# A change to a kernel

A Trainium2 kernel in raw Bass. Each change is traced through the code before it is run; then its result is given, and at the end why.

## The inputs

From the reference program:

~~~python
D_MODEL = 1024
BATCH = 1
SEQ = 1024
DEPTH = 1
MEM_LEN = 256
EPS = 1e-6
CONV_WIDTH = 3
A_WIDTH = D_MODEL // 2
HEAD_DIM = 64
ATTN_WIDTH = D_MODEL // 2
N_Q_HEADS = ATTN_WIDTH // HEAD_DIM
N_KV_HEADS = N_Q_HEADS // 4
KV_WIDTH = N_KV_HEADS * HEAD_DIM
WINDOW = 128
BLOCK = 128
ROPE_THETA = 500000.0
ROT_DIM = HEAD_DIM // 4
MEM_HEADS = 4
MEM_HEAD_DIM = D_MODEL // 8
MEM_WIDTH = MEM_HEADS * MEM_HEAD_DIM
N_BRANCHES = 3
IN_SIZES = (A_WIDTH, A_WIDTH, A_WIDTH, A_WIDTH,
            ATTN_WIDTH, KV_WIDTH, KV_WIDTH, ATTN_WIDTH,
            MEM_WIDTH, MEM_WIDTH,
            N_BRANCHES * D_MODEL)
IN_WIDTH = sum(IN_SIZES)
kernel_name = "hybrid_gated_conv_swa_memxattn_block"
_drawn_inputs = setup_inputs
def setup_inputs(seed: int = 0) -> dict:
    key = jax.random.key(seed)
    ks = jax.random.split(key, 14)
    f32 = jnp.float32
    nrm = lambda k, shape, fan_in: jax.random.normal(k, shape, f32) * (fan_in ** -0.5)
    gain = lambda k, shape: 1.0 + 0.05 * jax.random.normal(k, shape, f32)
    return {
        "x": jax.random.normal(ks[0], (BATCH, SEQ, D_MODEL), f32),
        "mem": jax.random.normal(ks[1], (BATCH, MEM_LEN, D_MODEL), f32),
        "g_pre": gain(ks[2], (DEPTH, D_MODEL)),
        "w_in": nrm(ks[3], (DEPTH, D_MODEL, IN_WIDTH), D_MODEL),
        "w_conv": nrm(ks[4], (DEPTH, CONV_WIDTH, A_WIDTH), CONV_WIDTH),
        "attn_sink": 0.5 * jax.random.normal(ks[5], (DEPTH, N_Q_HEADS), f32),
        "g_mem": gain(ks[6], (DEPTH, D_MODEL)),
        "w_mem_kv": nrm(ks[7], (DEPTH, D_MODEL, 2 * MEM_WIDTH), D_MODEL),
        "w_up_a": nrm(ks[8], (DEPTH, A_WIDTH, D_MODEL), A_WIDTH),
        "w_up_b": nrm(ks[9], (DEPTH, ATTN_WIDTH, D_MODEL), ATTN_WIDTH),
        "w_up_m": nrm(ks[10], (DEPTH, MEM_WIDTH, D_MODEL), MEM_WIDTH),
        "w_out": nrm(ks[11], (DEPTH, D_MODEL, D_MODEL), D_MODEL),
        "g_post": gain(ks[12], (DEPTH, D_MODEL)),
    }
def setup_inputs(seed=0):
    import zlib
    import numpy as np
    out = dict(_drawn_inputs(seed))
    spreads = {}
    factors = {'attn_sink': 64.0, 'g_mem': 8.0, 'w_up_b': 5.012}
    for name, (base, spread) in spreads.items():
        noise = np.random.default_rng([zlib.crc32(name.encode()), seed]).standard_normal(out[name].shape)
        drawn = base * np.exp(spread * noise) if base else spread * noise
        out[name] = __import__('jax').numpy.asarray(drawn.astype(out[name].dtype))
    for name, factor in factors.items():
        out[name] = (out[name] * factor).astype(out[name].dtype)
    return out
~~~

## The kernel

This version passes the check below. Parts that the changes do not touch are left out, as marked.

~~~python
from contextlib import ExitStack, contextmanager
import numpy as np
import concourse.bass as bass
from concourse import mybir
P = 128
D = 1024
SEQ = 1024
KC = D // P
NB = SEQ // P
HALF = 512
AW = D // 2
AC = AW // P
HEAD = 64
GROUP = 4
HEADS = 8
MEM = 256
MHEADS = 4
WIN = 3 * P
EPS = 1e-6
ROPE_THETA = 500000.0
ROT = HEAD // 4
# ... lines 22 to 26 left out
T_QKV = 0
T_CONV = T_QKV + 2 + AC
T_MA = T_CONV + 4 * AC
T_ZB = T_MA + 2 * KC
T_MQ = T_ZB + AC
T_MEM = T_MQ + AC
T_MB = T_MEM + 2 * MHEADS
T_ZM = T_MB + 2 * KC
# ... lines 35 to 45 stand in the diff
    if not (isinstance(count, int) and count == 0):
        eng.wait_ge(sem, count)
class Chain:
    def __init__(self, eng, sem):
        self.eng, self.sem, self.base, self.inside, self.turn = eng, sem, 0, 0, None
    def link(self, ins):
        self.inside += 1
        ins.then_inc(self.sem, 1)
        at = self.base + self.inside
        if self.turn is not None:
            i, first, per = self.turn
            at = (i - first) * per + at if first else i * per + at
        self.eng.wait_ge(self.sem, at)
    @contextmanager
    def loop(self, first, end, per):
        self.base, self.inside = self.base + self.inside, 0
        with self.eng.Fori(first, end) as i:
            self.turn = (i, first, per)
            yield i
        assert self.inside == per, (self.inside, per)
        self.base, self.inside, self.turn = self.base + per * (end - first), 0, None
def hybrid_layer(nc, x, mem, w8, wup, wmem, wout, g_pre, g_mem, g_post, w_conv, sink,
                 cos, sin, mask, ident_in, out):
    ctx = ExitStack()
    with ctx:
# ... lines 71 to 74 left out
        def sem(name):
            return ctx.enter_context(nc.semaphore(name))
        h_hi = sb("h_hi", [P, KC, SEQ], F32R)
        h_lo = sb("h_lo", [P, KC, SEQ], F32R)
        y_hi = sb("y_hi", [P, AC, SEQ], F32R)
        y_lo = sb("y_lo", [P, AC, SEQ], F32R)
        area_m = sb("area_m", [P, KC * SEQ])
        raw = sb("raw", [P, 2, D])
        w_hi = sb("w_hi", [P, 2, D], F32R)
        w_lo = sb("w_lo", [P, 2, D], F32R)
        area_a = sb("area_a", [P, AREA_A])
        maskb = sb("maskb", [P, 5 * P])
        ident = sb("ident", [P, P])
        gpre = sb("gpre", [P, KC])
        gmem = sb("gmem", [P, KC])
        wconv = sb("wconv", [P, 3, AC])
        sinkb = sb("sinkb", [P, HEADS])
        st = sb("st", [P, 12, 8])
        merged = area_m[:, :].rearrange("p (k s) -> p k s", k=KC)
        qT = area_a[:, Q0:K0].rearrange("p (c s) -> p c s", c=AC)
        kT = area_a[:, K0:K0 + SEQ]
        vtok = area_a[:, V0:V0 + SEQ].rearrange("p (b d) -> p b d", b=NB)
        qz = area_a[:, QZ0:QZ0 + 2 * GROUP * P].rearrange("p (g h q) -> p g h q", g=2, h=GROUP)
        probs = area_a[:, P0:P0 + GROUP * WIN].rearrange("p (h k) -> p h k", h=GROUP)
# ... lines 99 to 107 stand in the diff
        sinb = area_m[:, SIN0:SIN0 + SEQ]
        rot_t = area_m[:, ROT0:ROT0 + SEQ]
        vT = area_m[:, VT0:VT0 + SEQ]
        mkT = area_a[:, MK0:MK0 + MHEADS * MEM].rearrange("p (h m) -> p h m", h=MHEADS)
        mv = area_a[:, MV0:MV0 + 2 * AW].rearrange("p (b d) -> p b d", b=2)
        memx = area_a[:, MX0:MX0 + 2 * D].rearrange("p (b d) -> p b d", b=2)
        mnT = area_a[:, MN0:MN0 + KC * MEM].rearrange("p (k m) -> p k m", k=KC)
        mprobs = area_a[:, MP0:MP0 + MHEADS * MEM].rearrange("p (h m) -> p h m", h=MHEADS)
        mprobsT = area_a[:, MPT0:MPT0 + 2 * MHEADS * P].rearrange("p (b h q) -> p b h q", b=2, h=MHEADS)
        mqz = area_a[:, MQZ0:MQZ0 + MHEADS * P].rearrange("p (h q) -> p h q", h=MHEADS)
        wout_raw = area_a[:, 0:KC * D]
        gpostb = area_a[:, GP0:GP0 + D]
# ... lines 120 to 132 stand in the diff
        wout_landed = [sem(f"wout_landed{n}") for n in range(2)]
        raw_landed = [sem(f"raw_landed{p}") for p in range(2)]
        xres_landed = [sem(f"xres_landed{p}") for p in range(2)]
        stored = [sem(f"stored{p}") for p in range(2)]
        ssq_act = sem("ssq_act")
        var_made, root_made, xs_made = sem("var_made"), sem("root_made"), sem("xs_made")
# ... lines 139 to 144 stand in the diff
        sig_made, y_made, y_hi_made, y_ready = sem("sig_made"), sem("y_made"), sem("y_hi_made"), sem("y_ready")
        q_staged, v_staged = sem("q_staged"), sem("v_staged")
        scored, masked, nm_ready, exped = sem("scored"), sem("masked"), sem("nm_ready"), sem("exped")
        p_ready, turned, pt_act, pt_dve = sem("p_ready"), sem("turned"), sem("pt_act"), sem("pt_dve")
        pv_done, o_taken = sem("pv_done"), sem("o_taken")
        memx_ready, mem_turned, mn_made = sem("memx_ready"), sem("mem_turned"), sem("mn_made")
        mq_staged, mscored, mnm_ready, mexped = sem("mq_staged"), sem("mscored"), sem("mnm_ready"), sem("mexped")
        mp_ready, mturned, merged_done = sem("mp_ready"), sem("mturned"), sem("merged_done")
        wo_hi_made, wo_lo_made = sem("wo_hi_made"), sem("wo_lo_made")
        mb_hi_made, mb_lo_made = sem("mb_hi_made"), sem("mb_lo_made")
        sq_made, out_var, out_root, out_ready = sem("sq_made"), sem("out_var"), sem("out_root"), sem("out_ready")
        act_chain, dve_chain = sem("act_chain"), sem("dve_chain")
        block = ctx.enter_context(nc.Block())
        @block.sync
        def _(sp):
# ... lines 160 to 171 stand in the diff
            with sp.Fori(1, T_MA // 2) as i:
                for p in range(2):
                    sp.wait_ge(lo_made, 2 * i + (p - 1))
                    sp.dma_start(raw[:, p, :], w8[2 * i + p]).then_inc(raw_landed[p], 16)
# ... lines 176 to 227 left out
            for p in range(2):
                sp.wait_ge(stored[p], 16 * (NB // 2))
        @block.gpsimd
        def _(pool):
            def low_part(p, nth):
# ... lines 233 to 283 stand in the diff
                        for b in range(4):
# ... lines 285 to 293 stand in the diff
                for h in range(GROUP):
                    b = h % 2
                    if h < 2:
                        await_count(pe, pt_dve, 2 * i + g)
                        await_count(pe, pt_act, 4 * i + 2 * g)
                        pe.wait_ge(v_made, 2)
                    else:
                        pe.wait_ge(masked, 8 * i + (4 * g + h - 1))
                    pe.matmul(sa[:, b, 0:WIN], qz[:, g, h, :], window, start=True, stop=True).then_inc(scored, 1)
# ... lines 303 to 308 left out
            def values(i, g):
                if g == 0:
                    pe.wait_ge(v_staged, i + 1)
                    await_count(pe, o_taken, i)
                for j in range(3):
                    if j == 1:
                        pe.wait_ge(pt_dve, 2 * i + (g + 1))
                    else:
                        pe.wait_ge(pt_act, 4 * i + (2 * g + 1 + j // 2))
                    mm = pe.matmul(pv[:, :], vwin[:, j, g, :], probsT[:, j, :, :].rearrange("p h q -> p (h q)"),
# ... lines 319 to 358 stand in the diff
                pe.wait_ge(drained[p], t // 2)
                pe.wait_ge(raw_landed[p], 16 * (t // 2 + 1))
                if n < MHEADS:
                    for k in range(KC):
                        mm = pe.matmul(pm[:, p, 0:MEM], raw[:, p, k * P:(k + 1) * P], mnT[:, k, :],
                                       start=(k == 0), stop=(k == KC - 1))
                else:
                    for b in range(2):
                        for k in range(KC):
                            mm = pe.matmul(pm[:, p, b * P:(b + 1) * P], mnT[:, k, b * P:(b + 1) * P],
# ... lines 369 to 374 stand in the diff
                    pe.wait_ge(*((pt_act, i + 4 * NB), (pt_dve, i + 2 * NB))[b])
                    for h in range(2 * b, 2 * b + 2):
# ... lines 377 to 390 stand in the diff
                for h in range(MHEADS):
                    for b in range(2):
# ... lines 393 to 398 stand in the diff
            with pe.Fori(0, KC) as i:
                from_h(i, T_MM)
                pe.wait_ge(y_ready, 3 * AC)
# ... lines 402 to 425 left out
        def _(act):
            def split_next(p, t_half, nth):
                act.wait_ge(raw_landed[p], 16 * t_half + 16)
                nc.scalar.activation(w_hi[:, p, :], raw[:, p, :], ACT.Copy).then_inc(hi_made, 1)
# ... lines 430 to 454 stand in the diff
                act.wait_ge(tile_done, q + 1)
                if q == 1:
                    nc.scalar.copy(vT, pm[:, 1, :]).then_inc(drained[1], 1)
# ... lines 458 to 471 left out
                split_next(p, (q + 2) // 2, q + 3)
                if q == 2:
                    for n in range(2):
# ... lines 475 to 493 stand in the diff
                for h in range(GROUP):
                    ins = nc.scalar.activation(probs[:, h, :], probs[:, h, :], ACT.Exp,
                                               bias=st[:, 3, h:h + 1], accum_out=st[:, 5, h:h + 1])
                ins.then_inc(exped, 1)
            def take_probs(i, g):
                await_count(act, pv_done, 2 * i + g)
                for n, (j, bank) in enumerate(((0, 2), (2, 1))):
                    act.wait_ge(turned, 6 * i + (3 * g + j + 1))
# ... lines 502 to 520 stand in the diff
                act.wait_ge(tile_done, 2 * i + (t0 + q + 1))
                act.wait_ge(y_ready, 2 * i + (n0 + q))
                nc.scalar.activation(sig, pm[:, p, :], ACT.Sigmoid).then_inc(sig_made, 1)
                split_next(p, i + (t0 + q + 2) // 2, 2 * i + (split_index(t0) + q + 3))
                act.wait_ge(y_made, 2 * i + (n0 + q + 1))
                nc.scalar.activation(y_hi[:, 2 * i + q, :], sig, ACT.Copy).then_inc(y_hi_made, 1)
            act.wait_ge(drained[1], T_ZB // 2)
# ... lines 528 to 537 stand in the diff
                if n < MHEADS:
                    nc.scalar.copy(mkT[:, n, :], pm[:, p, 0:MEM]).then_inc(drained[p], 1)
                else:
# ... lines 541 to 577 left out
            def wout_high(half):
                act.wait_ge(wout_landed[half], 16)
                for k in range(KC):
                    n = half * KC + k
                    nc.scalar.activation(wo_hi[:, n * HALF:(n + 1) * HALF], wout_raw[:, n * HALF:(n + 1) * HALF],
                                         ACT.Copy).then_inc(wo_hi_made, 1)
            def merged_high(p, at):
                nc.scalar.activation(mb_hi[:, p * D:(p + 1) * D].rearrange("p (k q) -> p k q", k=KC), at,
# ... lines 586 to 595 stand in the diff
                nc.scalar.activation(tout[:, p, :], pm[:, p, :], ACT.Square,
                                     accum_out=st[:, 6, p:p + 1]).then_inc(sq_made, 1)
                if more:
# ... lines 599 to 609 left out
        def _(dve):
            chain = Chain(dve, dve_chain)
            link = chain.link
            def inv_root(var, root, r, t):
                link(nc.vector.reciprocal(r, root))
                link(nc.vector.tensor_tensor(t, r, r, ALU.mult))
# ... lines 616 to 646 stand in the diff
                                               op1=ALU.subtract).then_inc(h_made, 1)
            dve.wait_ge(rope_landed, 48)
            for n in range(1 + AC):
                dst = kT if n == 0 else qT[:, n - 1, :]
                dve.wait_ge(drained[0 if n == 0 else (n + 1) % 2], 1 if n == 0 else (n + 1) // 2 + 1)
                link(nc.vector.tensor_tensor(dst, q_raw, cosb, ALU.mult))
# ... lines 653 to 672 stand in the diff
                dve.wait_ge(drained[1], 2 * j + (T_CONV // 2 + 2))
                nc.vector.tensor_tensor(sig, conv_t, sig, ALU.mult).then_inc(y_made, 1)
                dve.wait_ge(y_hi_made, j + 1)
# ... lines 676 to 681 stand in the diff
            link(nc.vector.memset(vwin[:, :, 1, 0:HEAD], 0.0))
            def stage_q(at):
                link(nc.vector.tensor_copy(qz[0:HEAD, 0, :, :], qT[0:HEAD, :, at]))
                nc.vector.tensor_copy(qz[HEAD:P, 1, :, :], qT[HEAD:P, :, at]).then_inc(q_staged, 1)
            def softmax_head(i, g, mask_at):
                for h in range(GROUP):
                    dve.wait_ge(scored, 8 * i + (4 * g + h + 1))
                    nc.vector.memset(st[:, 11, GROUP * g + h:GROUP * g + h + 1], 0.0)
                    nc.vector.tensor_tensor_reduce(
                        out=probs[:, h, :], in0=sa[:, h % 2, 0:WIN], in1=maskb[:, mask_at:mask_at + WIN],
                        scale=float(HEAD) ** -0.5, scalar=-3.0e38, op0=ALU.add, op1=ALU.max,
                        accum_out=st[:, 0, h:h + 1]).then_inc(masked, 1)
                dve.wait_ge(masked, 8 * i + (4 * g + 4))
                sinks = sinkb[:, GROUP * g:GROUP * g + GROUP]
                link(nc.vector.tensor_tensor(st[:, 1, 0:4], st[:, 0, 0:4], sinks, ALU.max))
                link(nc.vector.tensor_scalar(st[:, 3, 0:4], st[:, 1, 0:4], -1.0, None, ALU.mult))
                nc.vector.tensor_tensor(st[:, 4, 0:4], sinks, st[:, 3, 0:4], ALU.add).then_inc(nm_ready, 1)
            def softmax_tail(i, g):
# ... lines 700 to 702 left out
                for h in range(GROUP):
                    ins = nc.vector.tensor_scalar(probs[:, h, :], probs[:, h, :], st[:, 6, h:h + 1], None, ALU.mult)
                ins.then_inc(p_ready, 1)
            def take_probs(i, g):
                dve.wait_ge(turned, 6 * i + (3 * g + 2))
                await_count(dve, pv_done, 2 * i + g)
                nc.vector.tensor_copy(probsT[:, 1, :, :],
                                      sa[:, 0, :].rearrange("p (h q) -> p h q", h=GROUP)).then_inc(pt_dve, 1)
            def take_output(i, at):
# ... lines 712 to 718 stand in the diff
                nc.vector.tensor_copy(vwin[:, :, 1, HEAD:P], vtok[:, window, HEAD:P]).then_inc(v_staged, 1)
                softmax_tail(i, 0)
                take_probs(i, 0)
                softmax_head(i, 1, mask_at)
# ... lines 723 to 738 stand in the diff
            def gated(i, q, t0, n0):
                p = q
# ... lines 741 to 743 left out
                at = bass.ds(2 * i + q, 1)
                nc.vector.tensor_tensor(sig, qT[:, at, :], sig, ALU.mult).then_inc(y_made, 1)
                dve.wait_ge(y_hi_made, 2 * i + (n0 + q + 1))
                nc.vector.tensor_tensor(y_lo[:, at, :], sig, y_hi[:, at, :].bitcast(F32),
                                        ALU.subtract).then_inc(y_ready, 1)
                dve.wait_ge(y_ready, 2 * i + (n0 + q + 1))
# ... lines 750 to 779 stand in the diff
                dve.wait_ge(tile_done, 2 * i + (t0 + 2))
                dve.wait_ge(drained[0], i + (t0 // 2 + 1))
                nc.vector.tensor_tensor(sig, sig, pm[:, 1, :], ALU.mult).then_inc(drained[1], 1)
                dve.wait_ge(drained[1], i + (t0 // 2 + 1))
                at = i if isinstance(i, int) else bass.ds(i, 1)
                nc.vector.tensor_tensor(merged[:, at, :], merged[:, at, :], sig, ALU.add).then_inc(merged_done, 1)
# ... lines 786 to 825 left out
            def merged_low(p, at, b1):
                dve.wait_ge(mb_hi_made, b1)
                nc.vector.tensor_tensor(mb_lo[:, p * D:(p + 1) * D].rearrange("p (k q) -> p k q", k=KC), at,
# ... lines 829 to 836 stand in the diff
            def out_block(i, p, more):
                dve.wait_ge(sq_made, 2 * i + (p + 1))
                var, root, r, t = (st[:, n, p:p + 1] for n in (7, 8, 9, 10))
# ... lines 840 to 860 left out
    half = ROT // 2
# ... lines 862 to 872 left out
    return cos, sin, strip, np.eye(P, dtype=np.float32)
# ... lines 874 to 877 left out
    pair = np.concatenate([np.r_[c * HEAD:(c + 1) * HEAD, (c + GROUP) * HEAD:(c + GROUP + 1) * HEAD]
                           for c in range(AC)])
    start = np.cumsum([0, AW, AW, AW, AW, AW, P, P, AW, AW, AW])
    a_b, a_c, a_x, a_z, b_q, b_k, b_v, b_z, m_q, m_z, gates = start
    cols = [np.arange(b_k, b_k + P), np.arange(b_v, b_v + P), b_q + pair]
# ... lines 883 to 887 left out
    w8 = _units(np, w_in[:, np.concatenate(cols)], np.arange(w_in.shape[1] // P))
# ... lines 889 to 905 left out
    ins = [nc.dram_tensor(f"in_{n}", a.shape, F32, kind="ExternalInput").ap() for n, a in arrays.items()]
# ... lines 907 to 910 left out
~~~

## The check

Each version is built for the chip and then run in the instruction-level simulator with its race detector on. The run must end, and the outputs must be finite and agree with the reference within bounds. A version can fail by a data race, a semaphore race, a deadlock, NaN or inf, wrong values, a read of memory that it has not written, or a refusal by the build. The simulator fills memory that was never written with NaN and refuses most reads of bytes that still belong to an earlier tile.

## Change 1, to the kernel above

~~~diff
--- before.py
+++ after.py
@@ -35,11 +35,11 @@
 T_MM = T_ZM + AC
 T_OUT = T_MM + 2 * KC
 Q0, K0, V0, QZ0, P0, PT0, VW0, SIG0, AREA_A = 0, 4096, 5120, 6144, 7168, 8704, 10240, 11008, 12032
-CS0, CU0, TA0 = 6144, 7168, 8200
 MK0, MV0, MX0, MN0 = 4096, 5120, 6144, 8192
 MP0, MPT0, MQZ0 = 6144, 7168, 10240
 GP0, TO0 = 8192, 9216
 QRAW0, SWAP0, COS0, SIN0, ROT0, VT0 = 0, 1024, 2048, 3072, 4096, 5120
+CU0, CS0, TA0 = 2048, 6144, 7168
 def split_index(t):
     return t if t < T_MEM else t - 2 * MHEADS
 def await_count(eng, sem, count):
@@ -99,9 +99,9 @@
         probsT = area_a[:, PT0:PT0 + 3 * GROUP * P].rearrange("p (j h q) -> p j h q", j=3, h=GROUP)
         vwin = area_a[:, VW0:VW0 + 3 * 2 * P].rearrange("p (j g d) -> p j g d", j=3, g=2)
         sig = area_a[:, SIG0:SIG0 + SEQ]
-        conv_c = area_a[:, CS0:CS0 + SEQ]
-        conv_cu = area_a[:, CU0:CU0 + SEQ + 2]
-        conv_t = area_a[:, TA0:TA0 + SEQ]
+        conv_c = area_m[:, CS0:CS0 + SEQ]
+        conv_cu = area_m[:, CU0:CU0 + SEQ + 2]
+        conv_t = area_m[:, TA0:TA0 + SEQ]
         q_raw = area_m[:, QRAW0:QRAW0 + SEQ]
         q_swap = area_m[:, SWAP0:SWAP0 + SEQ]
         cosb = area_m[:, COS0:COS0 + SEQ]
@@ -120,13 +120,15 @@
         tout = area_a[:, TO0:TO0 + 2 * D].rearrange("p (b d) -> p b d", b=2)
         wo_hi = h_hi[:, :, :].rearrange("p k s -> p (k s)")
         wo_lo = h_lo[:, :, :].rearrange("p k s -> p (k s)")
-        mb_hi = y_hi[:, :, :].rearrange("p c s -> p (c s)")
-        mb_lo = y_lo[:, :, :].rearrange("p c s -> p (c s)")
+        mb_hi = w_hi[:, :, :].rearrange("p b d -> p (b d)")
+        mb_lo = w_lo[:, :, :].rearrange("p b d -> p (b d)")
         pm = psum("pm", [P, 2, SEQ])
         sa = psum("sa", [P, 3, HALF])
         pv = psum("pv", [P, HALF])
         x_landed = [sem(f"x_landed{b}") for b in range(NB)]
+        ident_landed = sem("ident_landed")
         small_landed = sem("small_landed")
+        st_cleared = sem("st_cleared")
         rope_landed = sem("rope_landed")
         mem_landed = sem("mem_landed")
         gpost_landed = sem("gpost_landed")
@@ -139,6 +141,7 @@
         x_turned, h_hi_made, h_made = sem("x_turned"), sem("h_hi_made"), sem("h_made")
         hi_made, lo_made = sem("hi_made"), sem("lo_made")
         tile_done = sem("tile_done")
+        up_half_done = sem("up_half_done")
         drained = [sem(f"drained{p}") for p in range(2)]
         swapped, roped = sem("swapped"), sem("roped")
         v_turned, v_made = sem("v_turned"), sem("v_made")
@@ -160,12 +163,13 @@
             for b in range(NB):
                 sp.dma_start(area_m[:, b * D:(b + 1) * D], x[b * P:(b + 1) * P, :]).then_inc(x_landed[b], 16)
                 if b == 1:
-                    for dst, src in ((ident[:, :], ident_in), (gpre[:, :], g_pre), (gmem[:, :], g_mem),
-                                     (wconv[:, :, :], w_conv), (sinkb[:, :], sink), (maskb[:, :], mask)):
-                        sp.dma_start(dst, src).then_inc(small_landed, 16)
-                if b == 3:
-                    for p in range(2):
-                        sp.dma_start(raw[:, p, :], w8[p]).then_inc(raw_landed[p], 16)
+                    sp.dma_start(ident[:, :], ident_in).then_inc(ident_landed, 16)
+                    sp.dma_start(gpre[:, :], g_pre).then_inc(ident_landed, 16)
+                if b == 5:
+                    sp.dma_start(raw[:, 0, :], w8[0]).then_inc(raw_landed[0], 16)
+            sp.dma_start(raw[:, 1, :], w8[1]).then_inc(raw_landed[1], 16)
+            for dst, src in ((gmem[:, :], g_mem), (wconv[:, :, :], w_conv), (sinkb[:, :], sink), (maskb[:, :], mask)):
+                sp.dma_start(dst, src).then_inc(small_landed, 16)
             sp.wait_ge(x_turned, 8)
             sp.dma_start(cosb, cos).then_inc(rope_landed, 16)
             sp.dma_start(sinb, sin).then_inc(rope_landed, 16)
@@ -233,51 +237,62 @@
                 pool.wait_ge(hi_made, nth)
                 nc.gpsimd.tensor_tensor(w_lo[:, p, :], raw[:, p, :], w_hi[:, p, :].bitcast(F32),
                                         ALU.subtract).then_inc(lo_made, 1)
+            low_part(0, 1)
             pool.wait_ge(x_turned, 8)
             nc.gpsimd.memset(q_swap, 0.0).then_inc(rope_landed, 16)
-            with pool.Fori(0, split_index(T_OUT) // 2) as i:
+            low_part(1, 2)
+            with pool.Fori(1, split_index(T_OUT) // 2) as i:
                 for p in range(2):
                     low_part(p, 2 * i + (p + 1))
         @block.tensor
         def _(pe):
-            def product(t_half, p, chunks, src_hi, src_lo, nth, ready=None):
-                await_count(pe, drained[p], t_half)
-                pe.wait_ge(hi_made, nth)
-                pe.wait_ge(lo_made, nth)
-                for half in range(2):
+            def product(t_half, p, chunks, src_hi, src_lo, nth, first=0, last=None, ready=None):
+                last = 2 * chunks if last is None else last
+                if first == 0:
+                    await_count(pe, drained[p], t_half)
+                for step in range(first, last):
+                    half, k = divmod(step, chunks)
                     if ready is not None:
-                        ready(half)
+                        ready(step)
+                    if step == 0:
+                        pe.wait_ge(hi_made, nth)
+                        pe.wait_ge(lo_made, nth)
                     cols = slice(half * HALF, (half + 1) * HALF)
-                    for k in range(chunks):
-                        hi, lo = w_hi[:, p, k * P:(k + 1) * P], w_lo[:, p, k * P:(k + 1) * P]
-                        pe.matmul(pm[:, p, cols], hi, src_hi[:, k, cols], start=(k == 0), stop=False)
-                        pe.matmul(pm[:, p, cols], hi, src_lo[:, k, cols], start=False, stop=False)
-                        mm = pe.matmul(pm[:, p, cols], lo, src_hi[:, k, cols], start=False,
-                                       stop=(k == chunks - 1))
-                mm.then_inc(tile_done, 1)
-            def from_h(i, t0, q=0, ready=None):
-                at = (t0 + q) // 2 + i
-                product(at, q % 2, KC, h_hi, h_lo, 2 * i + (split_index(t0) + q + 1), ready)
-            def from_y(i, t0):
-                product(t0 // 2 + i, 1, AC, y_hi, y_lo, 2 * i + (split_index(t0) + 2))
-            pe.wait_ge(small_landed, 96)
+                    hi, lo = w_hi[:, p, k * P:(k + 1) * P], w_lo[:, p, k * P:(k + 1) * P]
+                    pe.matmul(pm[:, p, cols], hi, src_hi[:, k, cols], start=(k == 0), stop=False)
+                    pe.matmul(pm[:, p, cols], hi, src_lo[:, k, cols], start=False, stop=False)
+                    mm = pe.matmul(pm[:, p, cols], lo, src_hi[:, k, cols], start=False, stop=(k == chunks - 1))
+                    if step == 2 * chunks - 1:
+                        mm.then_inc(tile_done, 1)
+                    elif k == chunks - 1 and chunks == AC:
+                        mm.then_inc(up_half_done, 1)
+            def from_h(i, t0, q=0, first=0, last=None, ready=None):
+                product((t0 + q) // 2 + i, q % 2, KC, h_hi, h_lo, 2 * i + (split_index(t0) + q + 1),
+                        first, last, ready)
+            def from_y(i, t0, first=0, last=None):
+                product(t0 // 2 + i, 1, AC, y_hi, y_lo, 2 * i + (split_index(t0) + 2), first, last)
             spare = [sa[:, 0, :], sa[:, 1, :], sa[:, 2, :], pv[:, :]]
-            for n in range(2 * KC):
+            def turn_x(n):
                 half, k = divmod(n, KC)
                 if k == 0:
-                    pe.wait_ge(xs_made, half + 1)
+                    pe.wait_ge(xs_made, 2 * half + 2)
                 if n >= 4:
                     pe.wait_ge(h_made, n - 3)
                 for b in range(4):
                     src = area_m[:, (4 * half + b) * D + k * P:(4 * half + b) * D + (k + 1) * P]
                     mm = pe.transpose(spare[n % 4][:, b * P:(b + 1) * P], src, ident[:, :])
                 mm.then_inc(x_turned, 1)
+            def turn_then_wait(step):
+                if step % KC == 0:
+                    for n in range(step, step + 4):
+                        turn_x(n)
+                elif step % KC <= 4:
+                    turn_x(step + 3)
+                pe.wait_ge(h_made, step + 1)
+            pe.wait_ge(ident_landed, 32)
             for q in range(2 + AC):
                 p = q % 2
-                if q < 2:
-                    pe.wait_ge(hi_made, q + 1)
-                ready = (lambda half: pe.wait_ge(h_made, KC * (half + 1))) if q == 0 else None
-                from_h(0, T_QKV, q, ready)
+                from_h(0, T_QKV, q, ready=turn_then_wait if q == 0 else None)
                 if q == 2:
                     pe.wait_ge(drained[1], 1)
                     for n in range(2):
@@ -285,9 +300,11 @@
                             mm = pe.transpose(sa[:, n, b * P:(b + 1) * P],
                                               vT[:, (4 * n + b) * P:(4 * n + b + 1) * P], ident[:, :])
                         mm.then_inc(v_turned, 1)
-            with pe.Fori(0, AC) as j:
+            def conv_tile(j, q):
+                product(2 * j + (T_CONV + q) // 2, q % 2, KC, h_hi, h_lo, 4 * j + (T_CONV + q + 1))
+            with pe.Fori(0, AC - 1) as j:
                 for q in range(4):
-                    product(2 * j + (T_CONV + q) // 2, q % 2, KC, h_hi, h_lo, 4 * j + (T_CONV + q + 1))
+                    conv_tile(j, q)
             def scores(i, g, window):
                 if g == 0:
                     pe.wait_ge(q_staged, i + 1)
@@ -319,40 +336,43 @@
                                    start=(g == 0 and j == 0), stop=(g == 1 and j == 2))
                 mm.then_inc(pv_done, 1)
             def merge_a(i, window, first=False):
-                def attention_head():
+                if not first:
                     scores(i, 0, window)
-                    if not first:
-                        values(i - 1, 1)
-                if not first:
-                    attention_head()
-                from_h(i, T_MA)
-                if first:
-                    attention_head()
+                    values(i - 1, 1)
+                from_h(i, T_MA, 0, 0, 10)
                 turn_probs(i, 0)
+                from_h(i, T_MA, 0, 10, 12)
                 scores(i, 1, window)
                 values(i, 0)
+                from_h(i, T_MA, 0, 12)
                 if first:
                     pe.wait_ge(y_ready, AC)
-                from_y(i, T_MA)
+                from_y(i, T_MA, 0, 6)
                 turn_probs(i, 1)
+                from_y(i, T_MA, 6)
+            for q in range(3):
+                conv_tile(AC - 1, q)
+            scores(0, 0, kT[:, 0:WIN])
+            conv_tile(AC - 1, 3)
             merge_a(0, kT[:, 0:WIN], first=True)
             with pe.Fori(1, NB - 1) as i:
                 merge_a(i, kT[:, bass.ds((i - 1) * P, WIN)])
             merge_a(NB - 1, kT[:, SEQ - WIN:SEQ])
             values(NB - 1, 1)
-            with pe.Fori(0, AC) as i:
+            with pe.Fori(0, AC // 2) as i:
                 for q in range(2):
                     from_h(i, T_ZB, q)
-            pe.wait_ge(memx_ready, 1)
-            for n in range(4):
-                if n >= 2:
-                    pe.wait_ge(mn_made, n - 1)
-                for kk in range(2):
-                    for b in range(2):
-                        k = 2 * n + kk
-                        mm = pe.transpose(sa[:, n % 2, kk * MEM + b * P:kk * MEM + (b + 1) * P],
-                                          memx[:, b, k * P:(k + 1) * P], ident[:, :])
-                mm.then_inc(mem_turned, 1)
+            for q in range(AC):
+                from_h(0, T_MQ, q)
+                if q == 1:
+                    pe.wait_ge(memx_ready, 1)
+                    for n in range(4):
+                        for kk in range(2):
+                            for b in range(2):
+                                k = 2 * n + kk
+                                mm = pe.transpose(spare[n][:, kk * MEM + b * P:kk * MEM + (b + 1) * P],
+                                                  memx[:, b, k * P:(k + 1) * P], ident[:, :])
+                        mm.then_inc(mem_turned, 1)
             pe.wait_ge(mn_made, 4)
             for n in range(2 * MHEADS):
                 p, t = n % 2, T_MEM + n
@@ -369,6 +389,7 @@
                                            raw[:, p, k * P:(k + 1) * P], start=(k == 0), stop=(k == KC - 1))
                 mm.then_inc(tile_done, 1)
             with pe.Fori(0, KC) as i:
+                from_h(i, T_MB, 0, 0, 3)
                 pe.wait_ge(mq_staged, i + 1)
                 pe.wait_ge(drained[1], (T_MEM + 8) // 2)
                 for b in range(2):
@@ -377,14 +398,14 @@
                         mm = pe.matmul(sa[:, b, (h % 2) * MEM:(h % 2 + 1) * MEM], mqz[:, h, :], mkT[:, h, :],
                                        start=True, stop=True)
                     mm.then_inc(mscored, 1)
-                from_h(i, T_MB)
+                from_h(i, T_MB, 0, 3)
                 pe.wait_ge(mp_ready, i + 1)
                 for b in range(2):
                     for h in range(MHEADS):
                         mm = pe.transpose(sa[:, b, h * P:(h + 1) * P], mprobs[:, h, b * P:(b + 1) * P], ident[:, :])
                     mm.then_inc(mturned, 1)
                 pe.wait_ge(y_ready, 2 * AC)
-                from_y(i, T_MB)
+                from_y(i, T_MB, 0, 6)
                 pe.wait_ge(pt_act, i + (4 * NB + 1))
                 pe.wait_ge(pt_dve, i + (2 * NB + 1))
                 pe.wait_ge(o_taken, i + NB)
@@ -393,6 +414,7 @@
                         mm = pe.matmul(pv[:, h * P:(h + 1) * P], mv[:, b, h * P:(h + 1) * P], mprobsT[:, b, h, :],
                                        start=(b == 0), stop=(b == 1))
                 mm.then_inc(pv_done, 1)
+                from_y(i, T_MB, 6)
             with pe.Fori(0, AC // 2) as i:
                 for q in range(2):
                     from_h(i, T_ZM, q)
@@ -430,25 +452,41 @@
             def after_tile(t0, per, i, p):
                 act.wait_ge(tile_done, per * i + (t0 + 1))
                 split_next(p, (per // 2) * i + (t0 + 2) // 2, per * i + (split_index(t0) + 3))
-            for b in range(0, NB, 2):
-                act.wait_ge(x_landed[b], 16)
-                nc.scalar.activation(area_a[:, (b // 2) * D:(b // 2 + 1) * D], area_m[:, b * D:(b + 1) * D],
-                                     ACT.Square, accum_out=st[:, 0, b:b + 1]).then_inc(ssq_act, 1)
-                if b % 4 == 2:
-                    half = b // 4
-                    if half == 0:
-                        split_next(0, 0, 1)
-                        split_next(1, 0, 2)
-                    act.wait_ge(var_made, half + 1)
-                    nc.scalar.activation(st[:, 2, 4 * half:4 * half + 4], st[:, 1, 4 * half:4 * half + 4],
-                                         ACT.Sqrt).then_inc(root_made, 1)
-            act.wait_ge(small_landed, 96)
-            for n in range(2 * KC):
+            act.wait_ge(st_cleared, 1)
+            nc.scalar.activation(st[:, 11, 0:1], st[:, 10, 0:1], ACT.Sqrt)
+            def high_of_h(n):
                 half, k = divmod(n, KC)
                 bank = [sa[:, 0, :], sa[:, 1, :], sa[:, 2, :], pv[:, :]][n % 4]
                 act.wait_ge(x_turned, n + 1)
                 nc.scalar.activation(h_hi[:, k, half * HALF:(half + 1) * HALF], bank, ACT.Identity,
                                      scale=gpre[:, k:k + 1]).then_inc(h_hi_made, 1)
+            def square_sum(b):
+                act.wait_ge(x_landed[b], 16)
+                nc.scalar.activation(area_a[:, b * D:(b + 1) * D], area_m[:, b * D:(b + 1) * D],
+                                     ACT.Square, accum_out=st[:, 0, b:b + 1]).then_inc(ssq_act, 1)
+            def roots(pair):
+                cols = slice(2 * pair, 2 * pair + 2)
+                act.wait_ge(var_made, pair + 1)
+                nc.scalar.activation(st[:, 2, cols], st[:, 1, cols], ACT.Sqrt).then_inc(root_made, 1)
+            for b in range(5):
+                square_sum(b)
+                if b in (1, 3):
+                    roots(b // 2)
+            act.wait_ge(ident_landed, 32)
+            high_of_h(0)
+            square_sum(5)
+            for n in (1, 2):
+                high_of_h(n)
+            roots(2)
+            split_next(0, 0, 1)
+            for n in range(3, KC):
+                high_of_h(n)
+            for b in (6, 7):
+                square_sum(b)
+            roots(3)
+            split_next(1, 0, 2)
+            for n in range(KC, 2 * KC):
+                high_of_h(n)
             act.wait_ge(h_made, 2 * KC)
             for q in range(2 + AC):
                 p = q % 2
@@ -475,19 +513,23 @@
                         act.wait_ge(v_turned, n + 1)
                         nc.scalar.copy(vtok[:, 4 * n:4 * n + 4, :],
                                        sa[:, n, :].rearrange("p (b d) -> p b d", b=4)).then_inc(v_made, 1)
-            with act.Fori(0, AC) as j:
+            def conv_tiles(j):
                 act.wait_ge(tile_done, 4 * j + (T_CONV + 1))
                 act.wait_ge(drained[1], 2 * j + T_CONV // 2)
                 nc.scalar.copy(conv_c, pm[:, 0, :]).then_inc(drained[0], 1)
                 split_next(0, 2 * j + (T_CONV + 2) // 2, 4 * j + (T_CONV + 3))
                 after_tile(T_CONV + 1, 4, j, 1)
                 after_tile(T_CONV + 2, 4, j, 0)
+            def conv_z(j):
                 act.wait_ge(tile_done, 4 * j + (T_CONV + 4))
                 act.wait_ge(drained[1], 2 * j + (T_CONV // 2 + 1))
                 nc.scalar.activation(sig, pm[:, 1, :], ACT.Sigmoid).then_inc(sig_made, 1)
                 split_next(1, 2 * j + (T_CONV + 5) // 2, 4 * j + (T_CONV + 6))
                 act.wait_ge(y_made, j + 1)
                 nc.scalar.activation(y_hi[:, j, :], sig, ACT.Copy).then_inc(y_hi_made, 1)
+            with act.Fori(0, AC - 1) as j:
+                conv_tiles(j)
+                conv_z(j)
             def exps(i, g):
                 act.wait_ge(nm_ready, 2 * i + (g + 1))
                 nc.scalar.activation(st[:, 4, 4:8], st[:, 4, 0:4], ACT.Exp)
@@ -502,19 +544,22 @@
                     nc.scalar.copy(probsT[:, j, :, :],
                                    sa[:, bank, :].rearrange("p (h q) -> p h q", h=GROUP)).then_inc(pt_act, 1)
             def merge_a(i):
-                exps(i, 0)
+                take_probs(i, 0)
+                exps(i, 1)
                 act.wait_ge(tile_done, 2 * i + (T_MA + 1))
                 act.wait_ge(drained[1], i + T_MA // 2)
                 nc.scalar.activation(sig, pm[:, 0, :], ACT.Sigmoid).then_inc(drained[0], 1)
                 split_next(0, i + (T_MA + 2) // 2, 2 * i + (T_MA + 3))
-                take_probs(i, 0)
-                exps(i, 1)
+                take_probs(i, 1)
                 act.wait_ge(tile_done, 2 * i + (T_MA + 2))
                 split_next(1, i + (T_MA + 2) // 2, 2 * i + (T_MA + 4))
-                take_probs(i, 1)
+            conv_tiles(AC - 1)
+            exps(0, 0)
+            conv_z(AC - 1)
             act.wait_ge(y_ready, AC)
             merge_a(0)
             with act.Fori(1, NB) as i:
+                exps(i, 0)
                 merge_a(i)
             def gated(i, q, t0, n0):
                 p = q
@@ -528,10 +573,10 @@
             with act.Fori(0, AC // 2) as i:
                 for q in range(2):
                     gated(i, q, T_ZB, AC)
+            act.wait_ge(var_made, 5)
+            nc.scalar.activation(st[:, 2, 0:2], st[:, 1, 0:2], ACT.Sqrt).then_inc(root_made, 1)
             for q in range(2):
                 after_tile(T_MQ + q, 2, 0, q)
-            act.wait_ge(var_made, 3)
-            nc.scalar.activation(st[:, 2, 0:2], st[:, 1, 0:2], ACT.Sqrt).then_inc(root_made, 1)
             for n in range(2 * MHEADS):
                 p, t = n % 2, T_MEM + n
                 act.wait_ge(tile_done, t + 1)
@@ -586,10 +631,10 @@
                                      ACT.Copy).then_inc(mb_hi_made, 1)
             wout_high(0)
             act.wait_ge(merged_done, 2 * KC)
-            for b in range(2):
-                merged_high(b, merged[:, :, b * P:(b + 1) * P])
-                if b == 0:
-                    wout_high(1)
+            merged_high(0, merged[:, :, 0:P])
+            wout_high(1)
+            act.wait_ge(tile_done, T_OUT)
+            merged_high(1, merged[:, :, P:2 * P])
             def out_block(i, p, more):
                 act.wait_ge(tile_done, 2 * i + (T_OUT + p + 1))
                 await_count(act, stored[p], 16 * i)
@@ -616,31 +661,31 @@
                 link(nc.vector.tensor_tensor(t, t, var, ALU.mult))
                 link(nc.vector.tensor_scalar(t, t, -0.5, 1.5, ALU.mult, ALU.add))
                 link(nc.vector.tensor_tensor(r, r, t, ALU.mult))
-            for half in range(2):
-                for b in (4 * half + 1, 4 * half + 3):
-                    dve.wait_ge(x_landed[b], 16)
-                    link(nc.vector.tensor_tensor_reduce(
-                        out=area_a[:, (4 + b // 2) * D:(5 + b // 2) * D], in0=area_m[:, b * D:(b + 1) * D],
-                        in1=area_m[:, b * D:(b + 1) * D], scale=1.0, scalar=0.0, op0=ALU.mult, op1=ALU.add,
-                        accum_out=st[:, 0, b:b + 1]))
-                dve.wait_ge(ssq_act, 2 * half + 2)
-                cols = slice(4 * half, 4 * half + 4)
+            nc.vector.memset(st[:, :, :], 0.0).then_inc(st_cleared, 1)
+            dve.wait_ge(st_cleared, 1)
+            def scale_pair(pair):
+                cols = slice(2 * pair, 2 * pair + 2)
+                dve.wait_ge(ssq_act, 2 * pair + 2)
                 nc.vector.tensor_scalar(st[:, 1, cols], st[:, 0, cols], 1.0 / D, EPS, ALU.mult,
                                         ALU.add).then_inc(var_made, 1)
-                dve.wait_ge(var_made, half + 1)
-                dve.wait_ge(root_made, half + 1)
+                dve.wait_ge(var_made, pair + 1)
+                dve.wait_ge(root_made, pair + 1)
                 inv_root(st[:, 1, cols], st[:, 2, cols], st[:, 9, cols], st[:, 10, cols])
-                for b in range(4 * half, 4 * half + 4):
-                    if b % 2 == 0:
-                        dve.wait_ge(x_landed[b], 16)
+                for b in range(2 * pair, 2 * pair + 2):
                     ins = nc.vector.tensor_scalar(area_m[:, b * D:(b + 1) * D], area_m[:, b * D:(b + 1) * D],
                                                   st[:, 9, b:b + 1], None, ALU.mult)
                 ins.then_inc(xs_made, 1)
-            dve.wait_ge(small_landed, 96)
+            scale_pair(0)
+            scale_pair(1)
+            dve.wait_ge(ident_landed, 32)
             for n in range(2 * KC):
                 half, k = divmod(n, KC)
                 cols = slice(half * HALF, (half + 1) * HALF)
                 bank = [sa[:, 0, :], sa[:, 1, :], sa[:, 2, :], pv[:, :]][n % 4]
+                if n == 3:
+                    scale_pair(2)
+                if n == KC:
+                    scale_pair(3)
                 dve.wait_ge(h_hi_made, n + 1)
                 nc.vector.scalar_tensor_tensor(out=h_lo[:, k, cols], in0=bank, scalar=gpre[:, k:k + 1],
                                                in1=h_hi[:, k, cols].bitcast(F32), op0=ALU.mult,
@@ -653,20 +698,24 @@
                 dve.wait_ge(swapped, 64 * (n + 1))
                 link(nc.vector.tensor_tensor(rot_t, q_swap, sinb, ALU.mult))
                 nc.vector.tensor_tensor(dst, dst, rot_t, ALU.add).then_inc(roped, 1)
+            dve.wait_ge(small_landed, 64)
             nc.vector.memset(conv_cu[:, 0:1], 0.0)
             link(nc.vector.memset(conv_cu[:, SEQ + 1:SEQ + 2], 0.0))
-            with chain.loop(0, AC, 3) as j:
+            def tap_weight(j, tap):
+                return wconv[:, tap, j:j + 1] if isinstance(j, int) else wconv[:, tap, bass.ds(j, 1)]
+            def conv_tiles(j):
                 dve.wait_ge(tile_done, 4 * j + (T_CONV + 2))
                 dve.wait_ge(drained[0], 2 * j + (T_CONV // 2 + 1))
                 nc.vector.tensor_tensor(conv_cu[:, 1:SEQ + 1], pm[:, 1, :], conv_c, ALU.mult).then_inc(drained[1], 1)
                 dve.wait_ge(drained[1], 2 * j + (T_CONV // 2 + 1))
-                link(nc.vector.tensor_scalar(conv_t, conv_cu[:, 0:SEQ], wconv[:, 0, bass.ds(j, 1)], None, ALU.mult))
+                link(nc.vector.tensor_scalar(conv_t, conv_cu[:, 0:SEQ], tap_weight(j, 0), None, ALU.mult))
                 for tap in (1, 2):
                     link(nc.vector.scalar_tensor_tensor(out=conv_t, in0=conv_cu[:, tap:tap + SEQ],
-                                                        scalar=wconv[:, tap, bass.ds(j, 1)], in1=conv_t,
+                                                        scalar=tap_weight(j, tap), in1=conv_t,
                                                         op0=ALU.mult, op1=ALU.add))
                 dve.wait_ge(tile_done, 4 * j + (T_CONV + 3))
                 nc.vector.tensor_tensor(conv_t, pm[:, 0, :], conv_t, ALU.mult).then_inc(drained[0], 1)
+            def conv_z(j):
                 dve.wait_ge(sig_made, j + 1)
                 dve.wait_ge(drained[0], 2 * j + (T_CONV // 2 + 2))
                 nc.vector.tensor_tensor(sig, pm[:, 1, :], sig, ALU.mult).then_inc(drained[1], 1)
@@ -676,6 +725,9 @@
                 nc.vector.tensor_tensor(y_lo[:, j, :], sig, y_hi[:, j, :].bitcast(F32),
                                         ALU.subtract).then_inc(y_ready, 1)
                 dve.wait_ge(y_ready, j + 1)
+            with chain.loop(0, AC - 1, 3) as j:
+                conv_tiles(j)
+                conv_z(j)
             nc.vector.memset(qz[HEAD:P, 0, :, :], 0.0)
             nc.vector.memset(qz[0:HEAD, 1, :, :], 0.0)
             nc.vector.memset(vwin[:, :, 0, HEAD:P], 0.0)
@@ -712,7 +764,6 @@
                 dve.wait_ge(pv_done, 2 * i + 2)
                 nc.vector.tensor_copy(qT[:, :, at], pv[:, :].rearrange("p (c q) -> p c q", c=AC)).then_inc(o_taken, 1)
             def merge_a(i, window, mask_at, before, after):
-                softmax_head(i, 0, mask_at)
                 if before is not None:
                     take_output(i - 1, before)
                 link(nc.vector.tensor_copy(vwin[:, :, 0, 0:HEAD], vtok[:, window, 0:HEAD]))
@@ -723,16 +774,22 @@
                 softmax_tail(i, 1)
                 if after is not None:
                     stage_q(after)
+                take_probs(i, 1)
                 dve.wait_ge(tile_done, 2 * i + (T_MA + 2))
                 dve.wait_ge(drained[0], i + (T_MA // 2 + 1))
                 at = i if isinstance(i, int) else bass.ds(i, 1)
                 nc.vector.tensor_tensor(merged[:, at, :], sig, pm[:, 1, :], ALU.mult).then_inc(drained[1], 1)
-                take_probs(i, 1)
             LINKS_A = 10
+            dve.wait_ge(v_made, 2)
             stage_q(slice(0, P))
+            conv_tiles(AC - 1)
+            softmax_head(0, 0, 2 * P)
+            conv_z(AC - 1)
             merge_a(0, slice(0, 3), 2 * P, None, slice(P, 2 * P))
             with chain.loop(1, NB - 1, LINKS_A) as i:
+                softmax_head(i, 0, P)
                 merge_a(i, bass.ds(i - 1, 3), P, bass.ds((i - 1) * P, P), bass.ds((i + 1) * P, P))
+            softmax_head(NB - 1, 0, 0)
             merge_a(NB - 1, slice(NB - 3, NB), 0, slice((NB - 2) * P, (NB - 1) * P), None)
             take_output(NB - 1, slice((NB - 1) * P, SEQ))
             dve.wait_ge(o_taken, NB)
@@ -750,30 +807,34 @@
             with dve.Fori(0, AC // 2) as i:
                 for q in range(2):
                     gated(i, q, T_ZB, AC)
-            with dve.Fori(0, AC // 2) as i:
-                for q in range(2):
-                    dve.wait_ge(tile_done, 2 * i + (T_MQ + q + 1))
-                    nc.vector.tensor_copy(qT[:, bass.ds(2 * i + q, 1), :], pm[:, q, :]).then_inc(drained[q], 1)
-                    dve.wait_ge(drained[q], i + ((T_MQ + q) // 2 + 1))
             dve.wait_ge(mem_landed, 32)
             for b in range(2):
                 link(nc.vector.tensor_tensor_reduce(out=mnT[:, 4 * b:4 * b + 4, :], in0=memx[:, b, :],
                                                     in1=memx[:, b, :], scale=1.0, scalar=0.0, op0=ALU.mult,
                                                     op1=ALU.add, accum_out=st[:, 0, b:b + 1]))
             nc.vector.tensor_scalar(st[:, 1, 0:2], st[:, 0, 0:2], 1.0 / D, EPS, ALU.mult, ALU.add).then_inc(var_made, 1)
-            dve.wait_ge(var_made, 3)
-            dve.wait_ge(root_made, 3)
+            dve.wait_ge(var_made, 5)
+            dve.wait_ge(root_made, 5)
             inv_root(st[:, 1, 0:2], st[:, 2, 0:2], st[:, 9, 0:2], st[:, 10, 0:2])
             for b in range(2):
                 ins = nc.vector.tensor_scalar(memx[:, b, :], memx[:, b, :], st[:, 9, b:b + 1], None, ALU.mult)
             ins.then_inc(memx_ready, 1)
+            def take_mq(q):
+                dve.wait_ge(tile_done, T_MQ + q + 1)
+                nc.vector.tensor_copy(qT[:, q, :], pm[:, q % 2, :]).then_inc(drained[q % 2], 1)
+            take_mq(0)
+            take_mq(1)
             for n in range(4):
                 dve.wait_ge(mem_turned, n + 1)
                 for kk in range(2):
                     k = 2 * n + kk
-                    ins = nc.vector.tensor_scalar(mnT[:, k, :], sa[:, n % 2, kk * MEM:(kk + 1) * MEM],
+                    ins = nc.vector.tensor_scalar(mnT[:, k, :], [sa[:, 0, :], sa[:, 1, :], sa[:, 2, :], pv[:, :]][n][:, kk * MEM:(kk + 1) * MEM],
                                                   gmem[:, k:k + 1], None, ALU.mult)
                 ins.then_inc(mn_made, 1)
+            take_mq(2)
+            take_mq(3)
+            for p in range(2):
+                dve.wait_ge(drained[p], T_MEM // 2)
             def stage_mq(at):
                 nc.vector.tensor_copy(mqz, qT[:, :, at]).then_inc(mq_staged, 1)
             def merge_in(i, t0, n0):
@@ -829,8 +890,20 @@
                                         mb_hi[:, p * D:(p + 1) * D].bitcast(F32).rearrange("p (k q) -> p k q", k=KC),
                                         ALU.subtract).then_inc(mb_lo_made, 1)
             wout_low(0)
-            merge_in(KC - 1, T_MM, KC)
-            merged_low(0, merged[:, :, 0:P], 1)
+            dve.wait_ge(drained[0], T_OUT // 2)
+            for half in range(2):
+                cols = slice(half * HALF, (half + 1) * HALF)
+                if half == 0:
+                    dve.wait_ge(up_half_done, 3 * KC)
+                    link(nc.vector.tensor_tensor(sig[:, cols], sig[:, cols], pm[:, 1, cols], ALU.mult))
+                else:
+                    dve.wait_ge(tile_done, T_OUT)
+                    nc.vector.tensor_tensor(sig[:, cols], sig[:, cols], pm[:, 1, cols], ALU.mult).then_inc(drained[1], 1)
+                    dve.wait_ge(drained[1], T_OUT // 2)
+                nc.vector.tensor_tensor(merged[:, KC - 1, cols], merged[:, KC - 1, cols], sig[:, cols],
+                                        ALU.add).then_inc(merged_done, 1)
+                if half == 0:
+                    merged_low(0, merged[:, :, 0:P], 1)
             wout_low(1)
             merged_low(1, merged[:, :, P:2 * P], 2)
             dve.wait_ge(gpost_landed, 16)
~~~

### Trace

1. The hunks in order.
- Offsets: conv_cu, conv_c and conv_t move from `area_a` to `area_m` at 2048, 6144 and 7168.
- `mb_hi`/`mb_lo` move from y to `w_hi`/`w_lo`.
- New semaphores: `ident_landed`, `st_cleared`, `up_half_done`.
- SP: the small loads are split over two counts and the raw loads come later.
- Pool: the first two `low_part` calls are peeled.
- PE: `product` works in steps; x transposes interleave with tile 0; the last conv tile is peeled around `scores(0, 0)`; the merge_a, MQ, memory and MB phases are re-cut.
- ACT: it takes all eight square sums; conv and merge_a are reordered; the memory root moves up; `merged_high(1)` gains a wait.
- DVE: scaling goes by pairs; the last conv is peeled; memory normalisation precedes MQ; the last merge is split in halves.

2. Conv buffers. `area_m` has 8192 columns. conv_cu covers 2048..3073, conv_c 6144..7167, conv_t 7168..8191, so all fit. conv_cu overlaps cosb and two columns of sinb. Could rope still read them? Both reads are inside `link(...)` on DVE, which waits before the memsets of conv_cu. conv_c replaces x block 6, and ACT has passed `act.wait_ge(h_made, 2 * KC)`, which follows every x transpose. vT at 5120..6143 is untouched. The merged rows over these columns are first written in merge_a, after conv ends.

3. Start of ACT and DVE. DVE clears `st`, and ACT waits `st_cleared` before reading st[10] and writing st[11]. `inv_root` rewrites st[10] after root_made 1, which follows that read on the FIFO queue. For pair 0, squares 0 and 1 give ssq_act 2, then var_made 1, then root_made 1. Pair 1 uses 4, 2, 2. The in-place scaling follows the ACT reads through ssq_act, and ACT itself waited `x_landed[b]`, so the dropped DVE waits are covered.

4. Could pair 2 or pair 3 deadlock? DVE calls `scale_pair(2)` at n=3, after h_hi_made 3. ACT has done squares 0..5 and high_of_h 0..2 before `roots(2)`, so ssq_act 6 holds and var_made 3 arrives. Pair 3 comes at n=8, after h_hi_made 8; ACT does squares 6 and 7 and then `roots(3)`. Both pairs meet.

5. PE tile 0.
- Step 0 transposes 0..3 (xs_made 2), waits h_made 1, then waits hi_made 1 and lo_made 1. ACT reaches `split_next(0, 0, 1)` after high 2 and roots(2), which need only x_turned 3. Pool does `low_part(0, 1)` first.
- Step 1 turns 4 (needs h_made 1); step 4 turns 7 (needs h_made 4).
- Step 8 turns 8..11 with xs_made 4, n=11 needing h_made 8, already met at step 7.
- Step 12 turns 15; step 15 waits h_made 16.
- Pool's x_turned 8 comes from step 4 and its `low_part(1, 2)` precedes tile 1. The loop then starts at count 3.
- Each spare bank is rewritten only after the h_made of its old content. pm lies in other banks.

6. Small loads. ident and gpre are awaited as 32 by PE, ACT and DVE. The other four total 64, awaited by DVE before `wconv`. sinkb, maskb and gmem are read by DVE later. No printed ACT line reads those four.

7. Peeled conv tile. PE runs tiles 18, 19, 20, scores(0,0), then tile 21. DVE does stage_q, conv_tiles(3), softmax_head, conv_z(3). ACT does conv_tiles(3), exps(0,0), conv_z(3). Is there a cycle? conv_tiles needs tile_done 21, which precedes scores. scores h=2 needs masked 1, which needs only DVE past conv_tiles. exps needs nm_ready 1 from the head. Tile 21 needs drained[1] 10, from the conv_cu product. conv_z gets sig_made 4 after exps. No cycle appears. qz and probs no longer overlap conv data; that was the old conv_cu range. The loop keeps three links per trip, as `assert self.inside == per` demands, and the peeled links use plain counts.

8. merge_a.
- The order of scores, values and turn_probs on PE is unchanged; only product steps move between them.
- For i=0: from_h needs drained[0] 11 (conv_tiles(3)); from_y needs drained[1] 11 and hi_made 24 (conv_z(3)).
- For general i, turn_probs(i,1) now precedes tile_done 2i+24. ACT correspondingly runs take_probs(i,1) before that wait, and DVE puts take_probs(i,1) before its tile wait.
- scores(i,1) wants pt_act 4i+2, from take_probs(i,0), which comes before ACT's tile_done wait.
- sig is overwritten after `drained[1], i + T_MA // 2`, DVE's read in the previous trip. At i=7 the same counts hold.
- Accumulation groups stay in pm while the interleaved work uses sa and pv.
- The DVE loop still holds softmax_head plus merge_a, so the ten links are unchanged.

9. Memory phase. The four transposes go to sa 0..2 and pv without a wait between them. Could pv still be read? memx_ready is raised by DVE after `dve.wait_ge(o_taken, NB)`, and the ACT reads of sa were awaited by values(7,1). var_made and root_made become 5, matching four pairs plus one. ACT waits var_made 5 before its MQ splits; PE tiles 42 and 43 need units split during ZB, so they run. Tile 44 needs drained[0] 22 from take_mq(0), which DVE does before the mnT copies. Tiles 44 and 45 raise both counts to 23, which the T_MEM products and DVE await. The SP lines that load memx are left out, so its position in the stream cannot be checked.

10. MB. from_h steps 0..2 now precede the memory scores, and from_y steps 6..7 follow the value products. `tile_done` of from_y therefore follows pt_act, pt_dve and o_taken. If ACT or DVE awaited that tile before copying mprobsT, a cycle would form. Those lines are left out. In the old PE order mturned already precedes from_y, which allows the copies first. Nothing printed shows a cycle.

11. The tail. `k == chunks - 1 and chunks == AC` fires once per printed from_y (MA and MB, eight each). The T_MM call is left out; eight there make 24 = 3*KC. Half 0 is read in pm bank 2 while PE writes bank 3, and `product` changes bank at step 4. merged_done 16 is raised by half 0, enough for columns 0..255. merged_high(0) overwrites w_hi[0], last read by tile 88, which PE completed before up_half_done 24. w_hi[1] is read by tile 89, and ACT waits `tile_done, T_OUT`. The low parts follow the high ones through mb_hi_made. Size 2*D fits. Blocks from 4 on read the second half of merged; mb_lo_made 2 comes from DVE after that add, though the PE lines that await it are unseen.

12. Weighing. No printed line gives a fault. The riskiest new access is mb_hi in `w_hi[:, 1, :]`, closed by `act.wait_ge(tile_done, T_OUT)`. The remaining risk is a deadlock through the unseen SP, ACT and DVE lines of steps 9 and 10. The forecast is a pass.

Verdict before the run: it passes the check (chance of passing: 79 in 100).

### Result

The version passed the check.

## Why change 1 passed

A near version failed with a data race:

~~~text
RaceCondition: Single-core race (core 0)
WRITE(y_hi) without proper synchronization with prior op READ(y_hi) which is PE instruction #3999, but this WRITE is only synchronized with PE instructions through #3996.
Prior Instruction I-2467 :  PE Matmult out=[dt.float32@pm_set+1536:[[2048, 128], [1, 512]]] in=[dt.float32r@y_hi_set+512:[[4096, 128], [1, 512]], dt.float32r@w_lo_set+1024:[[2048, 128], [1, 128]]] start_tensor_calc=False stop_tensor_calc=False tile_size=(128, 128) tile_position=(0, 0) 
[cut]
~~~

From that version to this one:

~~~diff
--- before.py
+++ after.py
@@ -121,6 +121,6 @@
         wo_hi = h_hi[:, :, :].rearrange("p k s -> p (k s)")
         wo_lo = h_lo[:, :, :].rearrange("p k s -> p (k s)")
-        mb_hi = y_hi[:, :, :].rearrange("p c s -> p (c s)")
-        mb_lo = y_lo[:, :, :].rearrange("p c s -> p (c s)")
+        mb_hi = w_hi[:, :, :].rearrange("p b d -> p (b d)")
+        mb_lo = w_lo[:, :, :].rearrange("p b d -> p (b d)")
         pm = psum("pm", [P, 2, SEQ])
         sa = psum("sa", [P, 3, HALF])
@@ -632,8 +632,8 @@
             wout_high(0)
             act.wait_ge(merged_done, 2 * KC)
-            for b in range(2):
-                merged_high(b, merged[:, :, b * P:(b + 1) * P])
-                if b == 0:
-                    wout_high(1)
+            merged_high(0, merged[:, :, 0:P])
+            wout_high(1)
+            act.wait_ge(tile_done, T_OUT)
+            merged_high(1, merged[:, :, P:2 * P])
             def out_block(i, p, more):
                 act.wait_ge(tile_done, 2 * i + (T_OUT + p + 1))
~~~

The easiest place to break is the early write of block 0's split merged tile. `dve.wait_ge(up_half_done, 3 * KC)` lets DVE finish half 0 of the last merge while PE still computes half 1. That add raises merged_done to 16, which releases ACT's `merged_high(0, ...)`.

In the near version `mb_hi` was `y_hi`, so that call wrote y_hi columns 0..1023. The named matmul reads y_hi+512 with w_lo+1024, which is half 1, k=0 of slot 1. At three matmuls a step, #3996 is likely the half-0 end that carries up_half_done, and #3999 the third matmul of the next step. The writer is not named; merged_high(0) is likely.

Now `mb_hi = w_hi[:, :, :].rearrange("p b d -> p (b d)")`. Row 0 is slot 0, last read by tile 88, which precedes tile 89's half-0 increment; Pool's read of it was awaited through lo_made. Row 1 is slot 1, which tile 89 still reads, so `act.wait_ge(tile_done, T_OUT)` (90) precedes merged_high(1). The low parts follow through mb_hi_made.

The rule, that a write must be ordered after every earlier read of its bytes, comes from the message. Before the change, merged_done 16 followed the whole last merge. Nothing here was run on a chip.

The trace in hindsight. The forecast was right. Step 11 decided it: row 0 closed by tile 88, row 1 by `tile_done, T_OUT`.

Step 5 is false in "which need only x_turned 3": `roots(2)` also waits var_made 3, hence ssq_act 6, and `split_next` waits raw_landed[0]; no cycle follows. Step 7 is false in "qz and probs no longer overlap conv data; that was the old conv_cu range": old conv_c, 6144..7167, covered qz; old conv_cu, 7168..8193, covered part of probs.

Steps 9 to 11 rested on left-out lines: the memx load, the MB copies, the T_MM call, and PE's waits on mb_lo_made. The pass settles those for the simulator only.

To carry over. When a semaphore raised halfway through a product releases a consumer early, list every buffer that the consumer's successors overwrite, and check that the other half no longer reads it or that a full-completion wait stands before the write.
